# A change to a kernel

A Trainium2 kernel in raw Bass. Each change is traced through the code before it is run; then its result is given, and at the end why.

## The inputs

From the reference program:

~~~python
D_MODEL = 1024
BATCH = 1
SEQ = 512
DEPTH = 1
GRID_W = 64
CTX_LEN = 256
N_MIXERS = 2
N_A_LAYERS = (DEPTH + N_MIXERS - 1) // N_MIXERS
N_B_LAYERS = DEPTH // N_MIXERS
POOL_WINDOWS = (2, 4, 8, 16)
POOL_GROUPS = 4
POOL_GROUP_DIM = D_MODEL // POOL_GROUPS
NA_HEADS = 16
NA_HEAD_DIM = D_MODEL // NA_HEADS
WIN_H = 8
WIN_W = 16
COL_BAND = 2 * WIN_W
D_FF = 2816
CONV_W = 3
ADA_CHUNKS = 6
EPS = 1e-6
NEG_INF = -1e30
DEPTH_2 = 2
CHUNK = 64
Q_BLOCK = 128
N_HEADS = 16
HEAD_DIM = 64
D_ATT = N_HEADS * HEAD_DIM
SSM_GROUP = 16
D_SSM = D_MODEL
N_GROUPS = D_SSM // SSM_GROUP
STATE = 64
_FF_RAW = -(-8 * D_MODEL // 3)
D_FF_2 = -(-_FF_RAW // 256) * 256
N_FOX = (DEPTH_2 + 1) // 2
N_S5 = DEPTH_2 // 2
DT_MIN = 1e-3
DT_MAX = 1e-1
_drawn_inputs = setup_inputs
def setup_inputs(seed=0):
    out = dict(first_inputs(seed))
    for name, value in second_inputs(seed + 1).items():
        if name != "x":
            out[name + "_2"] = value
    return out
def setup_inputs(seed=0):
    import zlib
    import numpy as np
    out = dict(_drawn_inputs(seed))
    spreads = {}
    factors = {'ffn_conv_b': 3.846,
     'fox_q_gain_2': 4.061,
     'fox_k_gain_2': 4.102,
     's5_lam_re_2': 200.0,
     'mix_post_gain_2': 2.757,
     'ffn_post_gain_2': 3.717,
     's5_log_dt_2': 37.28,
     's5_lam_im_2': 34.456,
     's5_b_re_2': 48.048,
     's5_b_im_2': 48.224,
     's5_c_re_2': 48.864,
     's5_c_im_2': 48.12}
    for name, (base, spread) in spreads.items():
        noise = np.random.default_rng([zlib.crc32(name.encode()), seed]).standard_normal(out[name].shape)
        drawn = base * np.exp(spread * noise) if base else spread * noise
        out[name] = jnp.asarray(drawn.astype(out[name].dtype))
    for name, factor in factors.items():
        out[name] = (out[name] * factor).astype(out[name].dtype)
    return out
~~~

## The kernel

This version passes the check below. Parts that the changes do not touch are left out, as marked.

~~~python
from contextlib import ExitStack
import numpy as np
import concourse.bass as bass
from concourse import mybir
P = 128
F32 = mybir.dt.float32
F32R = mybir.dt.float32r
BF16 = mybir.dt.bfloat16
ALU = mybir.AluOpType
ACT = mybir.ActivationFunctionType
D = 1024
T = 512
TB = T // P
KT = D // P
FF = 2816
HT = FF // P
# ... lines 17 to 24 left out
HEADS = 16
HD = D // HEADS
# ... lines 27 to 30 left out
CH = 16
GROUPS = D // CH
# ... lines 33 to 37 left out
HALF = T
# ... lines 39 to 47 left out
RING = 5
LEAD = 3
SW = D
WK = KT * P
TAIL = 4
UPS = 2 * HT
DNS = HT
HALF_DN = DNS // 2
S_POOL = 0
S_UP1 = S_POOL + 2
S_DN1 = S_UP1 + UPS
S_V = S_DN1 + DNS
S_QKG = S_V + KT
S_FO = S_QKG + 3 * KT
S_UP2 = S_FO + KT
S_DN2 = S_UP2 + UPS
S_S5I = S_DN2 + DNS
S_GLU = S_S5I + KT
S_S5O = S_GLU + KT
S_UP3 = S_S5O + KT
S_DN3 = S_UP3 + UPS
SLOTS = S_DN3 + DNS
SPLIT_PAIR = HALF_DN // 2
def landed_table():
    total, table = [0] * RING, []
    for n in range(SLOTS):
        parts = 1
        for first in (S_DN1, S_DN2, S_DN3):
            if first <= n < first + DNS and (n - first) % HALF_DN == SPLIT_PAIR:
                parts = 2
        total[n % RING] += 16 * parts
        table.append(total[n % RING])
# ... lines 80 to 84 left out
LAST = 5
# ... lines 86 to 94 left out
def build(nc, dram, out):
    with ExitStack() as ctx:
# ... lines 97 to 99 left out
        def region(cols):
            offset = top[0]
            top[0] += -(-4 * cols // 64) * 64
# ... lines 103 to 110 left out
        hh = at("hh", [KT, T], F32R, h_at)
        hl = at("hl", [KT, T], F32R, h_at + 4 * KT * T)
        raw_at = region(RING * SW)
        raw = at("raw", [RING, SW], F32, raw_at)
        w_lo = at("w_lo", [RING, SW], F32R, raw_at)
        whi_at = region(RING * SW)
        w_hi = at("w_hi", [RING, SW], F32R, whi_at)
# ... lines 118 to 141 left out
        bf_col = sb("bf_col", [1])
# ... lines 143 to 202 left out
        FX = 4 * D + 18 * T
# ... lines 204 to 206 left out
        wf_hi = in_hid("wf_hi", [KT, P], F32R, FX + 2 * T)
        wf_lo = in_hid("wf_lo", [KT, P], F32R, FX + 4 * T)
# ... lines 209 to 218 left out
        QW = NPW * CH
        KPAD = (BLK - 1) * CH
        KW = KPAD + P
        b_raw = in_h("b_raw", [2, PAIRS, CH], F32, 0)
        r_tab = in_h("r_tab", [2, 4, P], F32, 0)
        cc = in_h("cc", [2, PAIRS, CH], F32, D)
        bt = in_h("bt", [2, PAIRS, CH], F32, 2 * D)
# ... lines 226 to 228 left out
        prod_b = in_h("prod_b", [PAIRS, CH], F32, 4 * D + 8 * QW)
        btc = in_h("btc", [2, 4, CH], F32, 4 * D + 12 * QW)
        kt = in_h("kt", [8, KW], F32, 4 * D + 12 * QW + 8 * CH)
        dd = in_h("dd", [8, CH], F32, 4 * D + 12 * QW + 8 * CH + 8 * KW)
# ... lines 233 to 246 left out
        k_dram = nc.dram_tensor("k_scratch", (KT, CH, 8, KW), F32, kind="Internal").ap()
        u_dram = nc.dram_tensor("u_scratch", (KT, P, T), F32, kind="Internal").ap()
        y_dram = nc.dram_tensor("y_scratch", (KT, P, T), F32, kind="Internal").ap()
        q_dram = nc.dram_tensor("q_scratch", (KT, P, 8 * QW), F32, kind="Internal").ap()
        bank = [ctx.enter_context(nc.psum_tensor(f"bank{i}", [P, T], F32)) for i in range(8)]
# ... lines 252 to 261 left out
        raw_full = [sem(f"raw_full{i}") for i in range(RING)]
        hi_done = sem("hi_done")
        lo_done = sem("lo_done")
        slot_mm = sem("slot_mm")
# ... lines 266 to 294 left out
        yb_done = sem("yb_done")
# ... lines 296 to 301 left out
        hl_done = sem("hl_done")
# ... lines 303 to 335 left out
        z_ready = sem("z_ready")
# ... lines 337 to 373 left out
        def bank_a(q, b):
            return bank[4 - BANK_B[q] + b]
        def bank_b(q, b):
            return bank[BANK_B[q] + b]
        def vcols(name):
            return slice(VCOL[name], VCOL[name] + KT)
        def rows(g):
            return slice(STATE * (g % 2), STATE * (g % 2) + STATE)
# ... lines 382 to 390 left out
        CR = HD + 3 * HEADS
        def table_bank(q, t):
            return BANK_B[q] if t < 2 else 4 - BANK_B[q]
        def h_view(h, q, b, half):
            tiles = h[:, 4 * half:4 * half + 4, :]
            if q == 3:
                return tiles.rearrange("p k (s j) -> p k s j", s=BLK)[:, :, :, CH * b:CH * b + CH]
            return tiles[:, :, P * b:P * b + P]
        def t_view(src, q):
            if q == 3:
                return src.rearrange("p (k j s) -> p k s j", k=4, s=BLK)
            return src.rearrange("p (k t) -> p k t", k=4)
        def by_block(y):
            return y.rearrange("p (j s) -> p s j", s=BLK)
        def by_place(y):
            return y.rearrange("p (s j) -> p s j", s=BLK)
        @block.sync
        def _(sp):
            def ring_free(n):
                if n >= RING:
                    sp.wait_ge(slot_mm, n - RING + 1)
            def load_fm(n, src):
                ring_free(n)
                sp.dma_start(raw[:, n % RING, :], src).then_inc(raw_full[n % RING], 16)
            def load_tm(n, src):
                ring_free(n)
                sp.dma_start(raw[:, n % RING, :].rearrange("p (m c) -> p m c", m=4), src.rearrange("m p c -> p m c"))\
                  .then_inc(raw_full[n % RING], 16)
            def load_down(first, idx, dn):
                n, f, kp = first + idx, idx // HALF_DN, idx % HALF_DN
                low, high = dn[4 * f:4 * f + 4], dn[KT + 4 * f:KT + 4 * f + 4]
                w = 2 * P
                if kp < SPLIT_PAIR:
                    load_tm(n, low[:, :, w * kp:w * kp + w])
                elif kp > SPLIT_PAIR:
                    load_tm(n, high[:, :, w * kp - HALF_DN * P:w * kp - HALF_DN * P + w])
                else:
                    ring_free(n)
                    dst = raw[:, n % RING, :].rearrange("p (m k c) -> p k m c", m=4, k=2)
                    sp.dma_start(dst[:, 0], low[:, :, (HALF_DN - 1) * P:HALF_DN * P].rearrange("m p c -> p m c"))\
                      .then_inc(raw_full[n % RING], 16)
                    sp.dma_start(dst[:, 1], high[:, :, 0:P].rearrange("m p c -> p m c"))\
                      .then_inc(raw_full[n % RING], 16)
            def load_pairs(first, idx, src):
                load_tm(first + idx, src[4 * (idx // 4):4 * (idx // 4) + 4, :,
# ... lines 436 to 443 left out
            def load_gains(q):
                if POST[q]:
                    sp.wait_ge(yb_done, 4 * q)
# ... lines 447 to 470 left out
            for g in range(8):
                sp.dma_start(d16[0:CH, g, :], dram["vec"][CH * g:CH * g + CH, vcols("s5_d")]).then_inc(s5_small, 16)
# ... lines 473 to 475 left out
            for n in range(S_UP1, RING):
                load_fm(n, dram["up1"][n - S_UP1])
            for n in range(RING, RING + 2):
# ... lines 479 to 481 left out
            for n in range(RING + 2, S_DN1):
                load_fm(n, dram["up1"][n - S_UP1])
            def tables_at(idx, first, t0):
                for t in range(4):
# ... lines 486 to 489 left out
                    if idx == TABLE_SLOT[t] + 10:
# ... lines 491 to 493 left out
                        sp.dma_start(k_dram[i], kt[0:CH, :, :]).then_inc(k_out, 16)
# ... lines 495 to 497 left out
            def down_loads(first, dn, t0=None):
                for idx in range(DNS):
                    load_down(first, idx, dn)
                    if t0 is not None:
                        if idx == RING - 1:
# ... lines 503 to 506 left out
            load_pairs(S_V, 0, v_src[2])
            tables_at(DNS, S_DN1, 0)
            for idx in range(1, KT):
                load_pairs(S_V, idx, v_src[2])
                if idx == RING - 1:
                    sp.wait_ge(wf_zero, 1)
                    for c in range(0, P, 2 * HEADS):
                        sp.dma_start(wf_raw[:, :, c:c + HEADS], dram["fox_f"]).then_inc(wf_in, 16)
                        sp.dma_start(bf_col[c:c + HEADS, :], dram["fox_bf"]).then_inc(wf_in, 16)
                if idx == RING + 1:
                    load_gains(2)
            for j in range(KT):
                for t, part in enumerate((0, 1, 3)):
                    load_fm(S_QKG + 3 * j + t, dram["fox_in"][4 * j + part])
            for idx in range(KT):
                load_pairs(S_FO, idx, dram["fox_out"])
            for n in range(UPS):
                load_fm(S_UP2 + n, dram["up2"][n])
                if n == RING + 1:
                    load_gains(3)
            down_loads(S_DN2, dram["dn2"], KT // 2)
            load_fm(S_S5I, dram["s5_w"][0])
# ... lines 529 to 534 left out
            def w3_load(i):
                if i >= 2:
                    sp.wait_ge(w3_mm, i - 1)
                for s in range(BLK):
                    sp.dma_start(w3[s::BLK, i % 2, :, :], k_dram[i][:, :, KPAD - CH * s:KPAD - CH * s + P])\
# ... lines 540 to 548 left out
            def u_read(i):
# ... lines 550 to 552 left out
                sp.dma_start(ub[:, i, :].rearrange("p (g j) -> p g j", g=8),
                             u_dram[i].rearrange("(g c) (s j) -> (c s) g j", c=CH, s=BLK)).then_inc(ub_in[i % 2], 16)
# ... lines 555 to 557 left out
            def y_read(i):
# ... lines 559 to 561 left out
                src = y_dram[i].rearrange("(s c) (g j) -> g c s j", c=CH, g=8)
                for g in range(8):
                    sp.dma_start(yfm[CH * g:CH * g + CH, i, :].rearrange("c (s j) -> c s j", s=BLK), src[g])\
                      .then_inc(y_in[i % 4], 16)
            for idx in range(1, RING):
                load_fm(S_S5I + idx, dram["s5_w"][idx])
            sp.wait_ge(slot_mm, S_S5I)
# ... lines 569 to 574 left out
            for i in range(KT):
                load_fm(S_S5I + RING + i, dram["s5_w"][RING + i])
# ... lines 577 to 595 left out
            for m in range(RING, KT):
# ... lines 597 to 599 left out
            for n in range(UPS):
                load_fm(S_UP3 + n, dram["up3"][n])
                if n == RING + 1:
# ... lines 603 to 610 left out
        def _(act):
            own = Tally(act, act_own)
            def hi(n):
                if n >= SLOTS:
                    return
                act.wait_ge(raw_full[n % RING], RAW_LANDED[n])
                if n < S_UP1:
                    act.wait_ge(pool_ws, n + 1)
                act.activation(w_hi[:, n % RING, :], raw[:, n % RING, :], ACT.Copy).then_inc(hi_done, 1)
# ... lines 620 to 626 left out
            def squares_a(q, n_last):
                act.wait_ge(slot_mm, n_last + 1)
                for b in range(TB):
                    if b >= 2:
                        act.wait_ge(sqa_done, TB * q + b - 1)
                    act.activation(junk[:, b % 2, :], bank_a(q, b)[:, :], ACT.Square,
                                   scale=1 / 32, accum_out=ss_a[:, b:b + 1]).then_inc(sqa_done, 1)
            def evict_h(q, b):
                for h in range(2):
                    act.wait_ge(t_mm, 8 * q + 2 * b + h + 1)
                    src = bank_a(q, 2 * (b % 2) + h)[:, :]
                    act.activation(h_view(hh, q, b, h), t_view(src, q), ACT.Copy).then_inc(hh_done, 1)
            def boundary(q, first):
                for b in range(TB):
# ... lines 641 to 643 left out
                    act.activation(junk[:, b % 2, :], bank_b(q, b)[:, :], ACT.Square,
# ... lines 645 to 649 left out
                    if q == LAST:
# ... lines 651 to 669 left out
                if q == LAST:
# ... lines 671 to 674 left out
            def out_half(q, b):
                act.wait_ge(t_mm, 8 * q + 2 * b + 1)
                src = bank_a(q, 2 * (b % 2))[:, :]
                act.activation(of[:, 0:4, P * b:P * b + P], src.rearrange("p (k t) -> p k t", k=4), ACT.Copy)\
                   .then_inc(of_act, 1)
            def conv_up(first, f, base):
                for j in range(HT):
# ... lines 682 to 686 left out
                    for s in range(2):
                        hi(n + s + LEAD)
                        act.wait_ge(slot_mm, n + s + 1)
                        act.wait_ge(hid_done, HT * f + j)
                        act.activation(scr[:, 2 * s, :], bank[base + (2 * j + s) % 4][:, :], ACT.Identity,
# ... lines 692 to 695 left out
            def silu_up(first, f, base):
                for j in range(HT):
                    n = first + 2 * j
                    hi(n + LEAD)
                    act.wait_ge(slot_mm, n + 1)
                    if j >= 2:
                        act.wait_ge(val_done, HT * (f - 1) + j - 1)
                    act.activation(scr[:, j % 2, :], bank[base + (2 * j) % 4][:, :], ACT.Silu).then_inc(act_done, 1)
                    hi(n + 1 + LEAD)
            def store_tables(i, b0):
# ... lines 706 to 713 left out
                for t in range(2):
                    act.activation(kt[0:CH, 4 * t:4 * t + 4, KPAD:KW],
                                   bank[b0 + 2 + t][0:CH, :].rearrange("p (a b) -> p a b", a=4), ACT.Copy)\
                       .then_inc(kt_done, 1)
            def down(q, first, t0=None):
                for idx in range(DNS):
# ... lines 720 to 724 left out
                    act.wait_ge(slot_mm, first + idx + 1)
# ... lines 726 to 733 left out
            def s5_small_functions(part):
                if part == 1:
                    act.wait_ge(s5_small, 16 * 12)
                    act.activation(s5s[:, 3, :], s5s[:, 2, :], ACT.Exp).then_inc(s5_act, 1)
                if part == 2:
                    act.wait_ge(s5_par, 1)
                    act.activation(s5s[:, 6, :], s5s[:, 4, :], ACT.Exp).then_inc(s5_act, 1)
                if part == 3:
# ... lines 742 to 744 left out
            def startup():
# ... lines 746 to 777 left out
                for k in range(KT):
                    act.wait_ge(win_mm, k + 1)
                    act.activation(hh[:, k, :], bank[k][:, :], ACT.Copy).then_inc(vh_done, 1)
# ... lines 781 to 786 left out
                act.wait_ge(mx_done, hd + 1)
                for qb in range(QB):
                    w = P * (qb + 1)
                    act.activation(prob[:, P_AT[qb]:P_AT[qb] + w], S_AT[qb], ACT.Exp,
                                   bias=nmax[:, qb:qb + 1], accum_out=rsum[:, qb:qb + 1]).then_inc(exp_done, 1)
            def attend_pt(hd):
                act.wait_ge(pt_mm, hd + 1)
                if hd:
                    act.wait_ge(pv_mm, hd)
                for b, c, w in T_PARTS:
                    act.activation(pt_hi[:, c:c + w], b, ACT.Copy).then_inc(pth_done, 1)
# ... lines 798 to 804 stand in the diff
                    hi(S_V + idx + LEAD)
                    if idx == 4:
                        act.wait_ge(wf_in, 16 * 8)
                        act.activation(wf_hi[:, :, :], wf_raw[:, :, :], ACT.Copy).then_inc(wf_split, 1)
                    if idx == 5:
                        values_out(0, S_V + 3)
                values_out(1, S_V + KT - 1)
                act.preload_act_table_set("natural_log_exp_and_others")
                act.wait_ge(z_ready, 1)
                lz = cums[0:CR, :]
                own.add(act.activation(lz, f_z[0:CR, :], ACT.Abs))
# ... lines 816 to 819 left out
                for i in range(-1, KT):
# ... lines 821 to 827 left out
                    if nxt is not None:
                        act.wait_ge(slot_mm, n + 1)
# ... lines 830 to 834 left out
                    if nxt is not None:
                        hi(n + 1 + LEAD)
                        act.wait_ge(slot_mm, n + 2)
# ... lines 838 to 842 left out
                    if nxt is not None:
# ... lines 844 to 850 left out
                        act.wait_ge(slot_mm, n + 3)
# ... lines 852 to 862 left out
            def evict_u(i):
                act.wait_ge(slot_mm, S_S5I + i + 1)
# ... lines 865 to 874 left out
            def high_y(i):
                act.wait_ge(y_in[i % 4], 16 * BLK * (i // 4 + 1))
                act.activation(hh[:, i, :], yfm[:, i, :], ACT.Copy).then_inc(yh_done, 1)
# ... lines 878 to 886 left out
            def gate(m):
                act.wait_ge(slot_mm, S_GLU + m + 1)
                if m >= 2:
                    act.wait_ge(z_done, m - 1)
                act.activation(by_block(sg[:, m % 2, :]), by_place(bank[m][:, :]), ACT.Sigmoid).then_inc(sig_done, 1)
            def s5():
                for i in range(KT):
                    hi(S_S5I + i + LEAD)
# ... lines 895 to 923 left out
        def _(dve):
            own = Tally(dve, dve_own)
            def lo(n):
# ... lines 927 to 929 left out
                dve.tensor_tensor(w_lo[:, n % RING, :], raw[:, n % RING, :], w_hi[:, n % RING, :].bitcast(F32),
                                  ALU.subtract).then_inc(lo_done, 1)
# ... lines 932 to 938 left out
            def early_half(q):
# ... lines 940 to 943 left out
                for b in range(TB):
                    dve.wait_ge(sqa_done, TB * q + b + 1)
                    dve.tensor_tensor(ya[:, b, :], bank_a(q, b)[:, :], gpost[:, 0:HALF], ALU.mult).then_inc(ya_done, 1)
                dve.tensor_scalar(bias_a[:, :], ss_a[:, :], EPS, None, ALU.add).then_inc(bias_done, 1)
            def low_h(q, b):
                for h in range(2):
                    dve.wait_ge(hh_done, 8 * q + 2 * b + h + 1)
                    src = bank_a(q, 2 * (b % 2) + h)[:, :]
                    dve.tensor_tensor(h_view(hl, q, b, h), t_view(src, q), h_view(hh, q, b, h).bitcast(F32),
                                      ALU.subtract).then_inc(hl_done, 1)
            def out_half(q, b):
                dve.wait_ge(t_mm, 8 * q + 2 * b + 2)
                src = bank_a(q, 2 * (b % 2) + 1)[:, :]
                dve.tensor_copy(of[:, 4:8, P * b:P * b + P], src.rearrange("p (k t) -> p k t", k=4)).then_inc(of_dve, 1)
            def boundary(q, first):
                dve.wait_ge(ya_done, TB * (q + 1))
                for b in range(TB):
                    dve.wait_ge(sqb_done, TB * q + b + 1)
                    if q == LAST and b >= 2:
                        dve.wait_ge(t_mm, 8 * q + 2 * (b - 2) + 2)
                    dve.tensor_tensor(yb[:, b % 2, :], bank_b(q, b)[:, :], gpost[:, HALF:D], ALU.mult).then_inc(yb_done, 1)
# ... lines 965 to 969 left out
                    dve.wait_ge(yb_done, TB * q + b + 1)
# ... lines 971 to 974 left out
                    if q == LAST:
# ... lines 976 to 978 left out
                    if b:
                        low_h(q, b - 1)
# ... lines 981 to 986 left out
                    own.settle()
                    for h in range(2):
                        cols = slice(HALF * h, HALF * h + HALF)
                        norm = dve.scalar_tensor_tensor(htok[:, b % 2, cols], xt[:, b, cols], rn2[:, b:b + 1],
                                                        gpre[:, cols], ALU.mult, ALU.mult)
                        if q == 0:
                            own.add(norm)
                            own.settle()
                            norm = dve.tensor_tensor(htok[:, b % 2, cols], htok[:, b % 2, cols], gsh[:, cols], ALU.add)
                        norm.then_inc(h_tok, 1)
# ... lines 997 to 1006 stand in the diff
                    wt = ada[:, b, t * D:(t + 1) * D]
                    dot = dve.tensor_tensor_reduce(wt, wt, csil[:, :], 1.0, 0.0, ALU.mult, ALU.add,
                                                   accum_out=dots[:, 2 * b + t:2 * b + t + 1])
                dot.then_inc(ada_used, 1)
            def modulation(m, first=0, last=4):
                for b in range(first, last):
                    dve.wait_ge(ada_full[b], 16 * (m + 1))
                    two_dots(b)
                if last == 4:
                    i = MOD_ORDER[m]
# ... lines 1017 to 1022 left out
            def diagonal(dst, cols):
                shape = [P, KT, P]
                dve.tensor_tensor(dst[:, :, :], ident[:, :].unsqueeze(1).to_broadcast(shape),
                                  cols.unsqueeze(2).to_broadcast(shape), ALU.mult).then_inc(diag_done, 1)
# ... lines 1027 to 1031 left out
            def conv_up(first, f, base):
                for j in range(HT):
                    n = first + 2 * j
                    for s in range(2):
                        lo(n + s + LEAD)
                        c, b = scr[:, 2 * s, :], bank[base + (2 * j + s) % 4]
# ... lines 1038 to 1054 left out
            def silu_up(first, f, base):
                for j in range(HT):
# ... lines 1057 to 1059 left out
                    dve.wait_ge(slot_mm, n + 2)
                    p = scr[:, 2 + j % 2, :]
                    dve.tensor_tensor(p, scr[:, j % 2, :], bank[base + (2 * j + 1) % 4][:, :], ALU.mult)\
# ... lines 1063 to 1066 left out
            def by_power(table):
                return table.rearrange("p r (s c) -> p r s c", c=CH)
            def by_channel(table):
                return table.rearrange("p r (c s) -> p r s c", c=CH)
            def product(view, p1, m1, p2, m2, op, n):
                t = prod[:, :, 0:n * CH].rearrange("p r (s c) -> p r s c", c=CH)
# ... lines 1073 to 1077 left out
            def powers(t, i, n):
                return t[:, 4 * i:4 * i + 4, 0:n].unsqueeze(3).to_broadcast([P, 4, n, CH])
            def matrix(t, part, i, n):
                return t[:, part, 4 * i:4 * i + 4, :].unsqueeze(2).to_broadcast([P, 4, n, CH])
            def start_tables(t0):
                dve.wait_ge(slot_mm, S_DN1 if t0 == 0 else S_DN2)
                own.add(dve.memset(kt[0:CH, :, 0:KPAD], 0.0))
# ... lines 1085 to 1090 left out
                zr = z_re[:, :].unsqueeze(2).to_broadcast([P, PAIRS, CH])
                zi = z_im[:, :].unsqueeze(2).to_broadcast([P, PAIRS, CH])
                for part, other, op in ((0, 1, ALU.subtract), (1, 0, ALU.add)):
                    own.add(dve.tensor_tensor(bt[:, part, :, :], zr, b_raw[:, part, :, :], ALU.mult))
                    own.add(dve.tensor_tensor(prod_b[:, :, :], zi, b_raw[:, other, :, :], ALU.mult))
                    own.settle()
                    tt(bt[:, part, :, :], bt[:, part, :, :], prod_b[:, :, :], op)
            def scan_factors():
                def fac(e, part):
                    return factors[:, e, part, :]
# ... lines 1101 to 1134 left out
            def skip_taps(i):
                shape = [CH, 2, 4, CH]
                delta = ident[0:CH, 0:CH].unsqueeze(1).unsqueeze(1).to_broadcast(shape)
                d = d16[0:CH, :, i].rearrange("p (r h) -> p h r", h=2).unsqueeze(3).to_broadcast(shape)
                tt(dd[0:CH, :, :].rearrange("p (h r) c -> p h r c", h=2), delta, d, ALU.mult)
                dve.wait_ge(kt_done, 2 * i + 2)
                dve.tensor_tensor(kt[0:CH, :, KPAD:KPAD + CH], kt[0:CH, :, KPAD:KPAD + CH], dd[0:CH, :, :], ALU.add)\
# ... lines 1142 to 1159 left out
            def head_out(jj, head):
                r = slice(HD * head, HD * head + HD)
# ... lines 1162 to 1192 left out
                    dve.wait_ge(qf_done, 2 * nxt + t + 1)
                    dve.wait_ge(hr_done, 2 * nxt + t + 1)
                    own.add(dve.scalar_tensor_tensor(qf[:, t, :], qf[:, t, :], qk_gain[:, t:t + 1], hr[:, t, :],
                                                     ALU.mult, ALU.mult))
                    own.settle()
                    own.add(dve.tensor_copy(qk[:, 2 * t, :], qf[:, t, :]))
                    own.settle()
                    dve.tensor_tensor(qk[:, 2 * t + 1, :], qf[:, t, :], qk[:, 2 * t, :].bitcast(F32), ALU.subtract)\
                       .then_inc(qk_done, 1)
            def values_low(f):
# ... lines 1203 to 1215 stand in the diff
                dve.wait_ge(f_act, 1)
                tt(lf, lf, c, ALU.subtract)
                own.add(dve.tensor_tensor_scan(c, one, lf, 0.0, ALU.mult, ALU.add))
                own.settle()
                ts(z, c, -1.0, None, ALU.mult)
                own.add(dve.tensor_copy(c_tab[0:CR, :], z))
                own.settle()
                for first in (2 * HEADS, HD + 2 * HEADS):
                    low = slice(first, first + HEADS)
                    dve.tensor_tensor(c_tab[low, :], f_z[low, :], c_tab[low, :].bitcast(F32), ALU.subtract)\
                       .then_inc(sel_done, 1)
            def fox():
                own.add(dve.memset(bf_col[:, :], 0.0))
                dve.wait_ge(slot_mm, S_V)
# ... lines 1230 to 1232 left out
                tt(selcol[0:CR, :], ident[0:CR, 0:HEADS], ident[0:CR, 2 * HEADS:3 * HEADS], ALU.add)
                for c in (HD, HD + 2 * HEADS):
                    tt(selcol[0:CR, :], selcol[0:CR, :], ident[0:CR, c:c + HEADS], ALU.add)
                dve.tensor_copy(sel[0:CR, :, :], selcol[0:CR, :].unsqueeze(2).to_broadcast([CR, HEADS, P]))\
                   .then_inc(sel_done, 1)
                for idx in range(KT):
                    lo(S_V + idx + LEAD)
                    if idx == 4:
                        dve.wait_ge(wf_split, 1)
                        dve.tensor_tensor(wf_lo[:, :, :], wf_raw[:, :, :], wf_hi[:, :, :].bitcast(F32), ALU.subtract)\
# ... lines 1243 to 1286 left out
            def mac(half, first, step, n, e):
                def at_blocks(j):
                    return xs[:, half, :, :, j:j + (n - 1) * step + 1:step]
                hs = slice(HPAIRS * half, HPAIRS * half + HPAIRS)
# ... lines 1291 to 1300 left out
            def recurrence(half):
                dve.wait_ge(xs_done, 4 * half + 4)
                for e in range(LEVELS):
                    mac(half, 2 ** (e + 1) - 1, 2 ** (e + 1), NBLK >> (e + 1), e)
                    if half == 0 and e:
                        lo(S_GLU + e)
                top_step = 2 ** LEVELS
                for j in range(2 * top_step - 1, NBLK, top_step):
                    mac(half, j, top_step, 1, LEVELS)
                for e in reversed(range(LEVELS)):
                    mac(half, 3 * 2 ** e - 1, 2 ** (e + 1), (NBLK >> (e + 1)) - 1, e)
                dve.sem_inc(rec_done, 1)
            def gate(m):
                dve.wait_ge(sig_done, m + 1)
                z = sg[:, m % 2, :]
                own.add(dve.tensor_tensor(by_block(z), by_block(z), by_place(yfm[:, m, :]), ALU.mult))
# ... lines 1317 to 1320 left out
            def s5():
                for i in range(6):
                    lo(S_S5I + i + LEAD)
# ... lines 1324 to 1335 left out
            def startup():
# ... lines 1337 to 1385 left out
                for k in range(KT):
                    dve.wait_ge(vh_done, k + 1)
                    dve.tensor_tensor(hl[:, k, :], bank[k][:, :], hh[:, k, :].bitcast(F32), ALU.subtract)\
# ... lines 1389 to 1414 left out
        def _(pool):
# ... lines 1416 to 1425 left out
            own.add(pool.affine_select(out=ident[:, :], in_=ident[:, :], compare_op=ALU.not_equal, fill=1.0, base=0,
# ... lines 1427 to 1433 left out
            own.add(pool.affine_select(out=causal[:, :], in_=causal[:, :], compare_op=ALU.is_ge, fill=NEG, base=0,
# ... lines 1435 to 1438 left out
            for v, blk in enumerate((0, 1, 3)):
                for g, w in enumerate(WINDOWS):
                    own.add(pool.affine_select(out=band_f[:, v, g, :], in_=rcnt[:, g, P * blk:P * blk + BAND],
                                               compare_op=ALU.is_ge, fill=0.0, base=PAD + w // 2,
                                               pattern=[[-1, BAND]], channel_multiplier=1))
                    own.settle()
                    own.add(pool.affine_select(out=band_f[:, v, g, :], in_=band_f[:, v, g, :],
                                               compare_op=ALU.is_ge, fill=0.0, base=w // 2 - PAD - 1,
# ... lines 1447 to 1451 left out
            def s5_parameters():
# ... lines 1453 to 1461 left out
                for part in TWO_PI_PARTS:
                    ts(v(12), v(11), part, None, ALU.mult)
# ... lines 1464 to 1475 left out
                def power(dst, src, mul):
# ... lines 1477 to 1481 left out
                    tt(t1, pw_re[:, :, src], m_re, ALU.mult)
                    tt(t2, pw_im[:, :, src], m_im, ALU.mult)
                    tt(pw_re[:, :, dst], t1, t2, ALU.subtract)
                    tt(t1, pw_re[:, :, src], m_im, ALU.mult)
                    tt(t2, pw_im[:, :, src], m_re, ALU.mult)
                    tt(pw_im[:, :, dst], t1, t2, ALU.add)
                power(slice(2, 3), slice(1, 2), 1)
                power(slice(3, 5), slice(1, 3), 2)
                power(slice(5, 9), slice(1, 5), 4)
# ... lines 1491 to 1504 left out
            for i in range(KT):
                pool.wait_ge(yh_done, i + 1)
                pool.tensor_tensor(hl[:, i, :], yfm[:, i, :], hh[:, i, :].bitcast(F32), ALU.subtract).then_inc(y_done, 1)
        @block.tensor
        def _(pe):
            def passes(dst, w_h, w_l, r_h, r_l, first, last):
                pe.matmul(dst, w_h, r_h, start=first, stop=False, skip_group_check=True)
                pe.matmul(dst, w_h, r_l, start=False, stop=False, skip_group_check=True)
                return pe.matmul(dst, w_l, r_h, start=False, stop=last, skip_group_check=True)
            def fm_part(n, dst, rh, rl, k0, k1):
                s = n % RING
                for k in range(k0, k1):
                    mm = passes(dst, w_hi[:, s, P * k:P * k + P], w_lo[:, s, P * k:P * k + P], rh[:, k, :], rl[:, k, :],
                                k == 0, k == KT - 1)
                return mm
            def fm_slot(n, dst, rh, rl):
                pe.wait_ge(lo_done, n + 1)
                fm_part(n, dst, rh, rl, 0, KT).then_inc(slot_mm, 1)
            def tm_part(n, k, b, dst, ah, al, first, last):
                s = n % RING
                wh = w_hi[:, s, :].rearrange("p (m k c) -> p k m c", m=4, k=2)[:, k]
                wl = w_lo[:, s, :].rearrange("p (m k c) -> p k m c", m=4, k=2)[:, k]
                cols = slice(P * b, P * b + P)
                return passes(dst, ah[:, cols], al[:, cols], wh, wl, first, last)
            def transpose_block(q, b):
                for h in range(2):
                    if q == LAST:
                        pe.wait_ge(x_done, TB * q + b + 1)
                        if b >= 2:
                            pe.wait_ge(of_act, b - 1)
                            pe.wait_ge(of_dve, b - 1)
                    else:
                        pe.wait_ge(h_tok, 8 * q + 2 * b + h + 1)
                        if b >= 2:
                            pe.wait_ge(hl_done, 8 * q + 2 * (b - 2) + h + 1)
                    if q == 0 and b < 2:
                        pe.wait_ge(bc_done, 10)
                    pe.wait_ge(ya_done, TB * (q + 1))
                    dst = bank_a(q, 2 * (b % 2) + h)
                    for k in range(4):
                        cols = slice(P * (4 * h + k), P * (4 * h + k) + P)
                        src = xt[:, b, cols] if q == LAST else htok[:, b % 2, cols]
                        mm = pe.transpose(dst[:, P * k:P * k + P], src, ident[:, :])
                    mm.then_inc(t_mm, 1)
            def tail(q, slots, k0, kts, ah, al):
                for b in range(TB):
                    for i, n in enumerate(slots):
                        if b == 0:
                            pe.wait_ge(lo_done, n + 1)
                        for k in range(2):
                            kk = k0 + 2 * i + k
                            mm = tm_part(n, k, b, bank_b(q, b)[:, :], ah(kk), al(kk), kk == 0, kk == kts - 1)
                        if n == slots[-1]:
                            mm.then_inc(blk_mm, 1)
                        elif b == TB - 1:
                            mm.then_inc(slot_mm, 1)
                        if i == 0 and b >= 2:
                            transpose_block(q, b - 2)
# ... lines 1563 to 1576 stand in the diff
                    mm = pe.matmul(bank[b0 + k // 4][:, P * (k % 4):P * (k % 4) + P], ones_f[:, :], diag[:, k, :],
                                   start=True, stop=True)
                mm.then_inc(bc_mm, 1)
            def hid_part(part):
# ... lines 1581 to 1588 stand in the diff
                        elif i % 2 == 0:
                            pe.wait_ge(act_done, HT * f + (i - 4) // 2 + 1)
                        else:
                            pe.wait_ge(val_done, HT * (f - 1) + (i - 4) // 2 + 1)
                    fm_slot(first + i, bank[base + i % 4][:, :], hh, hl)
                    if f == 0 and i == 16:
                        bc(5, diag_gpost2, 4)
            def make_tables(q, t, i):
                b0 = table_bank(q, t)
                if t == 0:
                    pe.wait_ge(tap_done, UPS) if q == 1 else pe.wait_ge(val_done, HT)
# ... lines 1600 to 1610 left out
                for g in range(8):
                    dst = bank[b0 + 2 + g % 2][0:CH, P * (g // 2):P * (g // 2) + P]
# ... lines 1613 to 1616 left out
            def down(q, f, first, t0=None):
# ... lines 1618 to 1626 left out
                for idx in range(HALF_DN):
                    half_slot(first + idx, idx, lambda b: bank_a(q, b), before_a)
                    tables_after(idx)
                def before_b(idx):
                    if idx == 0:
                        if f == 0:
                            pe.wait_ge(tap_done, UPS)
# ... lines 1634 to 1638 left out
                for idx in range(HALF_DN - TAIL):
                    half_slot(first + HALF_DN + idx, idx, lambda b: bank_b(q, b), before_b)
# ... lines 1641 to 1645 left out
            def half_slot(n, idx, banks, before):
                pe.wait_ge(lo_done, n + 1)
                before(idx)
                for k in range(2):
                    kk = 2 * idx + k
                    for b in range(TB):
                        mm = tm_part(n, k, b, banks(b)[:, :], hid[:, kk, 0, :], hid[:, kk, 1, :], kk == 0, kk == HT - 1)
                mm.then_inc(slot_mm, 1)
            def startup():
# ... lines 1655 to 1671 left out
                for blk in range(TB):
# ... lines 1673 to 1676 left out
                    for k in range(KT):
                        cols = slice(P * k, P * k + P)
                        mm = passes(bank[k][:, t0:t0 + hi_c - lo_c], u_hi[:, blk, cols], u_lo[:, blk, cols],
# ... lines 1680 to 1686 left out
                pe.wait_ge(lo_done, S_POOL + 1)
                for b in range(TB):
                    mm = pool_slot(0, b, bank_a(0, b)[:, :])
                mm.then_inc(slot_mm, 1)
                pe.wait_ge(lo_done, S_POOL + 2)
                pe.wait_ge(bc_done, 6)
                for b in range(TB):
                    pool_slot(1, b, bank_b(0, b)[:, :]).then_inc(blk_mm, 1)
                pe.wait_ge(blk_mm, TB)
                pe.sem_inc(slot_mm, 1)
# ... lines 1697 to 1703 stand in the diff
                for g in range(2):
                    for k in range(2):
                        w = slice(2 * P * (2 * g + k), 2 * P * (2 * g + k) + 2 * P)
                        mm = passes(dst[:, 2 * P * g:2 * P * g + 2 * P], hh[:, 4 * s + 2 * g + k, cols],
                                    hl[:, 4 * s + 2 * g + k, cols], w_hi[:, s, w], w_lo[:, s, w],
                                    g == 0 and k == 0, g == 1 and k == 1)
                return mm
            def scores(jj, head):
                hd = 2 * jj + head
                r = slice(HD * head, HD * head + HD)
                cr = slice(HD * head, HD * head + 3 * HEADS)
# ... lines 1715 to 1717 left out
                for qb in (3, 0, 2, 1):
# ... lines 1719 to 1721 left out
                    dst, qs = S_AT[qb], slice(P * qb, P * qb + P)
# ... lines 1723 to 1740 left out
            def values(jj, head):
                hd = 2 * jj + head
                pe.wait_ge(pt_done, 3 * (hd + 1))
                if hd:
                    pe.wait_ge(o_done, hd)
                for kb in range(QB):
                    c, w = PT_AT[kb], T - P * kb
                    cols = slice(P * kb, P * kb + P)
                    mm = passes(PV_BANK[:, P * kb:T], vo_hi[:, jj + 1, cols], vo_lo[:, jj + 1, cols],
                                pt_hi[:, c:c + w], pt_lo[:, c:c + w], kb == 0, kb == QB - 1)
                mm.then_inc(pv_mm, 1)
            def forget_logits():
# ... lines 1753 to 1759 stand in the diff
                if nxt == 0:
                    pe.wait_ge(z_ready, 1)
                for t in range(2):
                    pe.wait_ge(sqh_done, 2 * nxt + t + 1)
                    pe.matmul(HS_BANK[t][:, :], blk64[:, :], sq[:, t, :], start=True, stop=True).then_inc(hs_mm, 1)
            def out_part(idx, blocks, last=False):
                n = S_FO + idx
                for k in range(2):
                    kk = 2 * idx + k
                    for b in blocks:
# ... lines 1770 to 1787 stand in the diff
                    nxt = i + 1 if i + 1 < KT else None
                    if i == 0:
                        pe.wait_ge(sel_done, 3)
                        pe.wait_ge(ident_done, 2)
                    if i >= 0:
                        scores(i, 0)
                    if i >= 1:
                        values(i - 1, 1)
                    if nxt is None:
                        pe.wait_ge(qf_done, 2 * KT)
                        pe.wait_ge(g_done, KT)
                        for idx in range(2):
                            pe.wait_ge(lo_done, S_FO + idx + 1)
# ... lines 1801 to 1805 left out
                        pe.wait_ge(lo_done, S_FO + 3)
# ... lines 1807 to 1814 left out
                    fm_slot(n, bank[0][:, :], hh, hl)
# ... lines 1816 to 1820 left out
                    fm_slot(n + 1, bank[1][:, :], hh, hl)
# ... lines 1822 to 1826 left out
                    fm_slot(n + 2, bank[0][:, :], hh, hl)
# ... lines 1828 to 1830 left out
            def fox_out():
# ... lines 1832 to 1835 left out
                for idx in range(3):
                    out_part(idx, (3,)).then_inc(slot_mm, 1)
                pe.wait_ge(lo_done, S_FO + 4)
                pe.wait_ge(o_done, 2 * KT)
                out_part(3, range(TB)).then_inc(slot_mm, 1)
# ... lines 1841 to 1864 left out
            def across(i):
# ... lines 1866 to 1868 left out
                for h in range(2):
                    for g in range(h, 8, 2):
                        for t in range(2):
                            mm = pe.matmul(bank[i][:, NBLK * g + 1:NBLK * g + NBLK], q2[rows(g), p, t, g // 2, CH:QW],
                                           xs[rows(g), i // 4, t, 4 * (i % 4) + g // 2, 0:NBLK - 1],
                                           start=False, stop=g == 7 and t == 1, skip_group_check=True)
                    mm.then_inc(out_half, 1)
                    pe.wait_ge(out_half, 2 * i + h + 1)
                pe.sem_inc(out_mm, 1)
            def glu_part(ms, k0, k1):
                pe.wait_ge(y_done, k1)
                for m in ms:
                    if k0 == 0:
                        pe.wait_ge(lo_done, S_GLU + m + 1)
                        pe.wait_ge(ye_done, m + 1)
                    mm = fm_part(S_GLU + m, bank[m][:, :], hh, hl, k0, k1)
# ... lines 1885 to 1892 stand in the diff
                    if i >= 2:
                        states(i - 2)
                        if i < 6:
                            inside(i - 2)
                states(KT - 2)
                inside(4)
                inside(5)
                states(KT - 1)
                inside(6)
                inside(7)
                for i in range(4):
# ... lines 1904 to 1910 left out
                glu_part(range(RING), 6, KT)
                for m in range(RING, KT):
                    glu_part([m], 0, KT)
                for idx in range(4):
                    n = S_S5O + idx
                    pe.wait_ge(lo_done, n + 1)
                    pe.wait_ge(sig_done, 4)
                    pe.wait_ge(z_done, 2 * idx + 2)
                    for k in range(2):
                        kk = 2 * idx + k
                        for b in range(TB):
                            mm = tm_part(n, k, b, bank_a(4, b)[:, :], z_hi[:, kk, :], z_lo[:, kk, :], kk == 0, kk == KT - 1)
                    mm.then_inc(slot_mm, 1)
# ... lines 1924 to 1946 left out
def layout(**a):
# ... lines 1948 to 1983 left out
    o["s5_b"] = np.ascontiguousarray(b.reshape(2, PAIRS, 2, STATE, CH).transpose(2, 3, 0, 1, 4)
                                     .reshape(P, 2, PAIRS, CH))
    c = np.stack([a["s5_c_re_2"][0], a["s5_c_im_2"][0]])
    o["s5_c"] = np.ascontiguousarray(c.reshape(2, PAIRS, 2, CH, STATE).transpose(2, 4, 0, 1, 3)
                                     .reshape(P, 2, PAIRS, CH))
# ... lines 1989 to 2005 left out
~~~

## The check

Each version is built for the chip and then run in the instruction-level simulator with its race detector on. The run must end, and the outputs must be finite and agree with the reference within bounds. A version can fail by a data race, a semaphore race, a deadlock, NaN or inf, wrong values, a read of memory that it has not written, or a refusal by the build. The simulator fills memory that was never written with NaN and refuses most reads of bytes that still belong to an earlier tile.

## Change 1, to the kernel above

~~~diff
--- before.py
+++ after.py
@@ -798,7 +798,7 @@
             def values_out(f, n):
                 act.wait_ge(slot_mm, n + 1)
                 for b in range(TB):
-                    src = (bank_a(1, b) if f == 0 else bank_b(1, b))[:, :].rearrange("p (j c) -> p j c", j=4)
+                    src = (bank_b(1, b) if f == 0 else bank_a(1, b))[:, :].rearrange("p (j c) -> p j c", j=4)
                     act.activation(vo_hi[:, 4 * f + 1:4 * f + 5, P * b:P * b + P], src, ACT.Copy).then_inc(vv_hi, 1)
             def fox():
                 for idx in range(KT):
@@ -997,10 +997,10 @@
                 if q == LAST:
                     out_half(q, TB - 1)
                     return
-                low_h(q, TB - 1)
                 if q == 0:
                     lo(first)
                 lo(first + 1)
+                low_h(q, TB - 1)
                 lo(first + 2)
             def two_dots(b):
                 for t in range(2):
@@ -1203,13 +1203,13 @@
                 for b in range(TB):
                     dve.wait_ge(vv_hi, TB * f + b + 1)
                     cols = slice(P * b, P * b + P)
-                    src = (bank_a(1, b) if f == 0 else bank_b(1, b))[:, :].rearrange("p (j c) -> p j c", j=4)
+                    src = (bank_b(1, b) if f == 0 else bank_a(1, b))[:, :].rearrange("p (j c) -> p j c", j=4)
                     dve.tensor_tensor(vo_lo[:, 4 * f + 1:4 * f + 5, cols], src,
                                       vo_hi[:, 4 * f + 1:4 * f + 5, cols].bitcast(F32), ALU.subtract).then_inc(vv_done, 1)
             def forget():
                 dve.wait_ge(f_mm, 1)
                 z, lf, one, c = f_z[0:CR, :], f_lf[0:CR, :], f_one[0:CR, :], cums[0:CR, :]
-                dve.tensor_scalar(z, bank[5][0:CR, :], bf_col[0:CR, 0:1], None, ALU.add).then_inc(z_ready, 1)
+                dve.tensor_scalar(z, bank[3][0:CR, :], bf_col[0:CR, 0:1], None, ALU.add).then_inc(z_ready, 1)
                 own.add(dve.memset(one, 1.0))
                 dve.wait_ge(z_ready, 1)
                 ts(lf, z, 0.0, None, ALU.min)
@@ -1563,14 +1563,26 @@
                 pe.wait_ge(blk_mm, TB * q + TB)
                 pe.sem_inc(slot_mm, 1)
                 transpose_block(q, TB - 2)
-                transpose_block(q, TB - 1)
-            def first_slot(q, n, dst):
+                if q == LAST:
+                    transpose_block(q, TB - 1)
+            def half_fm(q, n, dst, half, k0, k1):
+                s, cols = n % RING, slice(2 * P * half, 2 * P * half + 2 * P)
+                for k in range(k0, k1):
+                    if k % 4 == 0:
+                        pe.wait_ge(hl_done, 8 * q + 4 * half + 3 + k // 4)
+                    mm = passes(dst[:, cols], w_hi[:, s, P * k:P * k + P], w_lo[:, s, P * k:P * k + P],
+                                hh[:, k, cols], hl[:, k, cols], half == 0 and k == 0, half == 1 and k == KT - 1)
+                return mm
+            def first_slots(q, n, dsts):
                 pe.wait_ge(lo_done, n + 1)
                 pe.wait_ge(yb_done, TB * (q + 1))
-                pe.wait_ge(hl_done, 8 * q + 7)
-                fm_part(n, dst, hh, hl, 0, 4)
-                pe.wait_ge(hl_done, 8 * q + 8)
-                fm_part(n, dst, hh, hl, 4, KT).then_inc(slot_mm, 1)
+                half_fm(q, n, dsts[0], 0, 0, KT)
+                pe.wait_ge(lo_done, n + 2)
+                half_fm(q, n + 1, dsts[1], 0, 0, 4)
+                transpose_block(q, TB - 1)
+                half_fm(q, n + 1, dsts[1], 0, 4, KT)
+                for i in range(2):
+                    half_fm(q, n + i, dsts[i], 1, 0, KT).then_inc(slot_mm, 1)
             def bc(i, diag, b0):
                 pe.wait_ge(diag_done, i + 1)
                 for k in range(KT):
@@ -1581,8 +1593,8 @@
                 return lambda k: hid[:, k, part, :]
             def up(q, f, first):
                 base = BANK_B[q]
-                first_slot(q, first, bank[base][:, :])
-                for i in range(1, UPS):
+                first_slots(q, first, [bank[base], bank[base + 1]])
+                for i in range(2, UPS):
                     if i >= 4:
                         if f == 0:
                             pe.wait_ge(tap_done, i - 3)
@@ -1697,7 +1709,7 @@
                 pe.wait_ge(ya_done, TB)
                 bc(3, diag_amp2, 4)
                 bc(4, diag_sh2, 6)
-                for b in range(TB):
+                for b in range(TB - 1):
                     transpose_block(0, b)
             def pool_slot(s, b, dst):
                 cols = slice(P * b, P * b + P)
@@ -1753,7 +1765,7 @@
                 pe.wait_ge(wf_split, 2)
                 pe.wait_ge(vv_done, TB)
                 for k in range(KT):
-                    mm = passes(bank[5][:, :], wf_hi[:, k, :], wf_lo[:, k, :], hh[:, k, :], hl[:, k, :],
+                    mm = passes(bank[3][:, :], wf_hi[:, k, :], wf_lo[:, k, :], hh[:, k, :], hl[:, k, :],
                                 k == 0, k == KT - 1)
                 mm.then_inc(f_mm, 1)
             def head_sums(nxt):
@@ -1770,18 +1782,29 @@
                         mm = tm_part(n, k, b, bank_a(2, b)[:, :], vo_hi[:, kk, :], vo_lo[:, kk, :], kk == 0, kk == KT - 1)
                 return mm
             def fox():
-                for idx in range(KT):
-                    f, kp, n = idx // 4, idx % 4, S_V + idx
-                    pe.wait_ge(lo_done, n + 1)
-                    for k in range(2):
-                        kk = 2 * kp + k
-                        if idx == 0:
-                            pe.wait_ge(yb_done, 2 * TB)
-                            pe.wait_ge(hl_done, 8 + 8)
-                        for b in range(TB):
-                            dst = (bank_a(1, b) if f == 0 else bank_b(1, b))[:, :]
-                            mm = tm_part(n, k, b, dst, hh[:, kk, :], hl[:, kk, :], kk == 0, kk == KT - 1)
-                    mm.then_inc(slot_mm, 1)
+                def value_part(idx, k, blocks):
+                    f, kk = idx // 4, 2 * (idx % 4) + k
+                    for b in blocks:
+                        dst = (bank_b(1, b) if f == 0 else bank_a(1, b))[:, :]
+                        mm = tm_part(S_V + idx, k, b, dst, hh[:, kk, :], hl[:, kk, :], kk == 0, kk == KT - 1)
+                    return mm
+                pe.wait_ge(lo_done, S_V + 1)
+                pe.wait_ge(yb_done, 2 * TB)
+                pe.wait_ge(hl_done, 8 + 4)
+                value_part(0, 0, (0, 1))
+                value_part(0, 1, (0, 1))
+                pe.wait_ge(lo_done, S_V + 2)
+                value_part(1, 0, (0, 1))
+                transpose_block(1, TB - 1)
+                value_part(1, 1, (0, 1))
+                pe.wait_ge(hl_done, 8 + 8)
+                for idx in range(2):
+                    value_part(idx, 0, (2, 3))
+                    value_part(idx, 1, (2, 3)).then_inc(slot_mm, 1)
+                for idx in range(2, KT):
+                    pe.wait_ge(lo_done, S_V + idx + 1)
+                    value_part(idx, 0, range(TB))
+                    value_part(idx, 1, range(TB)).then_inc(slot_mm, 1)
                 forget_logits()
                 for i in range(-1, KT):
                     n = S_QKG + 3 * (i + 1)
@@ -1885,8 +1908,8 @@
                     if k1 == KT:
                         mm.then_inc(slot_mm, 1)
             def s5():
-                first_slot(3, S_S5I, bank[4][:, :])
-                for i in range(1, KT):
+                first_slots(3, S_S5I, [bank[4], bank[5]])
+                for i in range(2, KT):
                     if i >= 2:
                         pe.wait_ge(ut_done, i - 1)
                     fm_slot(S_S5I + i, bank[4 + i % 2][:, :], hh, hl)
~~~

### Trace

1. The diff, in order.
 - ACT `values_out` and DVE `values_low`: `bank_a(1, b)` and `bank_b(1, b)` are exchanged for f = 0 and f = 1.
 - DVE `boundary`: `low_h(q, TB - 1)` moves behind `lo(first + 1)`; semaphores hl_done, lo_done.
 - DVE `forget` and PE `forget_logits`: bank[5] becomes bank[3].
 - PE `tail`: the transpose of block 3 stays only for q == LAST.
 - PE `first_slot` becomes `half_fm` plus `first_slots`: two slots, column halves 0:256 and 256:512, waits on hl_done, transpose of block 3 in the middle.
 - PE `up`: starts at i = 2 after `first_slots`; startup transposes blocks 0 to 2 only.
 - PE `fox`: value slots 0 and 1 split by blocks (0, 1) and (2, 3).
 - PE `s5`: `first_slots(3, S_S5I, [bank[4], bank[5]])`, loop from i = 2.

2. Do the exchanged value banks agree? PE writes `bank_b(1, b) if f == 0 else bank_a(1, b)`; `values_out` and `values_low` read the same expression. The early products must avoid the bank_a banks 0 and 1 that `transpose_block(1, 2)` fills, as well as banks 2 and 3 that `transpose_block(1, 3)` fills, and the exchange, which puts them on bank_b, does that. PE waits `yb_done, 2 * TB` = 8 before overwriting bank_b, so the boundary's reads of bank_b by DVE are over, and each followed its sqb_done wait. This closes.

3. Is bank[3] free for the forget logits? Both definitions of the pair, `bank_a(q, b)` = bank[4 - B + b] and `bank_b` = bank[B + b], depend on BANK_B, whose line is left out. `forget_logits` waits `vv_done, TB` = 4, which covers the f = 0 banks, now bank_b(1). Bank 5 was in the old f = 0 group, bank_a(1), so BANK_B[1] is 0 if the groups are 0 to 3 and 4 to 7. Bank 3 is then bank_b(1, 3), drained by vv_done 4. The writer and the reader both name bank[3], so this closes.

4. Do the PSUM bits survive the split? `half == 0 and k == 0` gives start only on the first pass of columns 0:256. The Trainium skill's PSUM page states that such a matmul clears the has_written bits of the whole 2 KiB bank on the quadrants written, and that a matmul without it overwrites where the bit is clear. Half 1 starts with False at columns 256:512, finds clear bits, overwrites, then accumulates. Half 0 is not restarted. In `fox` each block has its own bank, and kk == 0 is still first for each. This closes.

5. Are increments preserved? In `first_slots`, half 1 of slot n, then of n + 1, each increments slot_mm once. In `fox` idx 0 and 1 increment once each after blocks 2 and 3, then idx 2 to 7 once each: 8 in all. In `up`, i = 0 and 1 come from `first_slots`, then 2 to 21: 22 in all. Counts agree.

6. Is there a cycle around block 3? PE now waits `lo_done, n + 2` before issuing transpose 3. DVE issues `lo(first + 1)` before `low_h(q, 3)`, so DVE is not waiting on hh_done from block 3 first. ACT must have issued `hi(first + 1)` before `evict_h(q, 3)`; lines 651 to 669 are left out and are unchanged by the diff. The loads for that slot need slot_mm values from the tail, and `pe.sem_inc(slot_mm, 1)` comes before. No cycle can be shown from printed lines.

7. Do the hl_done waits match the columns for q = 0 and q = 2? `h_view` for q other than 3 returns columns P * b to P * b + P. Half 0 is blocks 0 and 1. The wait is 8q + 4 * half + 3 + k // 4: for k = 0, 8q + 3, which is block 1, tiles 0 to 3; for k = 4, 8q + 4. For half 1 it is 8q + 7 and 8q + 8, the last block. hl_done follows hh_done in `low_h`, so hh is covered too. This closes for these q. For `fox`, the wait 8 + 4 covers blocks 0 and 1 in tm_part's columns, and 8 + 8 precedes blocks 2 and 3. That also closes.

8. Does the same mapping hold for q = 3, the `s5` call? `h_view` has `if q == 3:` and returns `rearrange("p k (s j) -> p k s j", s=BLK)[:, :, :, CH * b:CH * b + CH]`. `t_view` splits 128 tokens into j and s, with 16 values of j filling CH, so BLK = 8 and one s run is 512 / 8 = 64 columns. Block b therefore writes columns 64s + 16b to 64s + 16b + 15 for all s from 0 to 7. Block 0 writes 0:16, 64:80 and so on to 448:464. Block 2 writes 32:48, 96:112, 160:176, 224:240 and more. Block 3 writes 48:64, 112:128, 176:192, 240:256 and more. Half 0, columns 0:256, needs all four blocks.

9. What orders those reads? `half_fm(3, S_S5I, bank[4], 0, 0, KT)` waits hl_done 24 + 3 = 27 and then 28, which cover blocks 0 and 1 only. It reads `hh[:, k, 0:256]` and `hl[:, k, 0:256]`. For block 2, `transpose_block(3, 2)` sits at the end of `tail`, just before. Its t_mm lets ACT `evict_h(3, 2)` write hh columns 32:48 and DVE `low_h(3, 2)` write hl, raising hl_done to 29 and 30. PE has no wait on 29 or 30 before the half-0 matmuls.

10. Could another wait stand in? `yb_done, TB * (q + 1)` = 16 is met by the b = 3 yb product, which precedes `low_h(q, 2)` in that iteration. `lo_done, n + 1` belongs to `lo(first)`, which for q = 3 is not in the printed tail of `boundary` (`if q == 0:`), so it comes elsewhere in a left-out place. `lo_done, n + 2` does follow `low_h(3, 2)`, but it is only waited for after slot n's whole half 0. On the printed waits, ACT's and DVE's writes of block 2 are concurrent with PE's reads.

11. What about block 3? PE reads its columns in slot n half 0 before it issues `transpose_block(3, 3)`, so these writes always come later through t_mm. That pair is ordered but the wrong way round: columns 48:64 and so on hold old bytes, and both first slots get stale products. The old code waited for 31 before any use and for 32 before tiles 4 to 7. The numbers are wrong as well, on every schedule.

12. The weighing: the q = 0, 1 and 2 parts hold on the printed lines. The s5 call applies a token-order half to an interleaved layout. It gives unordered block-2 accesses to hh and hl, and certain stale reads of block 3. The race detector meets the overlapping accesses during the run, before outputs are compared, so a data race is the forecast, with wrong values next.

Verdict before the run: it fails with a data race (chance of passing: 4 in 100).

### Result

The version read memory that it had not written, or went out of bounds.

~~~text
RuntimeError: Attempt to read data for sbuf tensor hh_50 (id: 7) accessed memory that's potentially conflicting with
  - r_tab_146 (line 99, 
~~~

## Why change 1 failed

Another version passed the same check. Against the failing version:

~~~diff
--- before.py
+++ after.py
@@ -1566,12 +1566,16 @@
                 if q == LAST:
                     transpose_block(q, TB - 1)
             def half_fm(q, n, dst, half, k0, k1):
-                s, cols = n % RING, slice(2 * P * half, 2 * P * half + 2 * P)
+                s = n % RING
+                def part(t):
+                    if q == 3:
+                        return by_place(t)[:, :, 2 * CH * half:2 * CH * half + 2 * CH]
+                    return t[:, 2 * P * half:2 * P * half + 2 * P]
                 for k in range(k0, k1):
                     if k % 4 == 0:
                         pe.wait_ge(hl_done, 8 * q + 4 * half + 3 + k // 4)
-                    mm = passes(dst[:, cols], w_hi[:, s, P * k:P * k + P], w_lo[:, s, P * k:P * k + P],
-                                hh[:, k, cols], hl[:, k, cols], half == 0 and k == 0, half == 1 and k == KT - 1)
+                    mm = passes(part(dst[:, :]), w_hi[:, s, P * k:P * k + P], w_lo[:, s, P * k:P * k + P],
+                                part(hh[:, k, :]), part(hl[:, k, :]), half == 0 and k == 0, half == 1 and k == KT - 1)
                 return mm
             def first_slots(q, n, dsts):
                 pe.wait_ge(lo_done, n + 1)
~~~

The cause is in `half_fm`: `cols = slice(2 * P * half, 2 * P * half + 2 * P)`, used on `hh[:, k, cols]` for q = 3. There `h_view` interleaves the blocks: block b fills 16 columns at 64s + 16b for s = 0 to 7. Columns 0:256 therefore hold parts of all four blocks, while the waits 27 and 28 cover only blocks 0 and 1.

Block 3's `transpose_block(q, TB - 1)` is issued later, so columns such as 48:64 were not yet rewritten for this use. `r_tab = in_h("r_tab", [2, 4, P], F32, 0)` is 1024 fp32 values, the size of `hh[:, 0:2, :]`. The message reports that the bytes of `hh` read there conflict with `r_tab`. The read is likely the first one, k = 0 of slot `S_S5I`; the message names no instruction.

The rule is the check's own: most reads of bytes still belonging to another tensor are refused. The earlier `first_slot` was protected by waits for 31 and 32, all four blocks.

The repair's `by_place(t)[:, :, 2 * CH * half:2 * CH * half + 2 * CH]` takes 32 of each 64 columns, exactly blocks 0 and 1 or 2 and 3, for `dst`, `hh` and `hl`. This cures the order. A chip would multiply table values as activations and give wrong results (not run).

The trace in hindsight. Steps 8, 9 and 11 reached the faulty lines and their arithmetic holds. The wrong step is 12, with its root in step 11: "columns 48:64 and so on hold old bytes". Whose bytes they were was not asked. The printed `r_tab` and `b_raw`, both `in_h` at offset 0, and the check's sentence on bytes of an earlier tile pointed to a refused read.

Step 12 then assumed that "The race detector meets the overlapping accesses" first. The block 3 read is early on every schedule, since PE itself issues the transpose afterwards, so a refused read deserved weighing beside the block 2 overlap. Step 11's own words "on every schedule" said so.

Step 2 is loose: "banks 2 and 3" are indices of bank_a; with the BANK_B[1] = 0 inferred in step 3 they are bank[6] and bank[7]. Step 5 miscounts `up`: `UPS = 2 * HT` is 44, so i runs from 2 to 43 and there are 44 increments, not 22; its conclusion that the counts agree still holds. The possible block 2 race and the wrong values named in the trace are absent from the passing version, whose halves match their waits.

To carry over. When a matmul over a full width is split into halves guarded by block counts, map each half's columns to the blocks for every layout the helper serves. Where a block is still unwritten, look up which overlaid tensor owns its bytes before choosing between a race, wrong values and a refused read.
